# A change to a kernel

A Trainium2 kernel in raw Bass. Each change is traced through the code before it is run; then its result is given, and at the end why.

## The inputs

From the reference program:

~~~python
D_MODEL = 1024
BATCH = 1
SEQ = 1024
DEPTH = 1
CHUNK = 64
Q_BLOCK = 128
PLE_DIM = 256
D_FF = 4 * D_MODEL
EPS = 1e-6
GLA_HEADS = 4
GLA_DK = D_MODEL // 16
GLA_DV = D_MODEL // 8
GLA_GATE_RANK = 16
GLA_TAU = 16.0
GLA_WIDTH = GLA_HEADS * GLA_DV
MLA_HEADS = 8
MLA_NOPE = 64
MLA_ROPE = 32
MLA_V = 64
MLA_QK = MLA_NOPE + MLA_ROPE
MLA_Q_RANK = 256
MLA_KV_RANK = 128
MLA_WIDTH = MLA_HEADS * MLA_V
ROPE_THETA = 10000.0
D_MIX = GLA_WIDTH + MLA_WIDTH
IN_SPLITS = (GLA_HEADS * GLA_DK, GLA_HEADS * GLA_DK, GLA_WIDTH, GLA_GATE_RANK,
             GLA_WIDTH, MLA_Q_RANK, MLA_KV_RANK, MLA_ROPE)
D_IN = (GLA_HEADS * GLA_DK * 2 + GLA_WIDTH * 2 + GLA_GATE_RANK
        + MLA_Q_RANK + MLA_KV_RANK + MLA_ROPE)
POOL_WINDOWS = (2, 4, 8, 16)
N_POOL_GROUPS = len(POOL_WINDOWS)
POOL_WIDTH = D_MODEL // 2
POOL_GC = POOL_WIDTH // N_POOL_GROUPS
HEAD_DIM = 64
N_Q_HEADS = (D_MODEL // 2) // HEAD_DIM
N_KV_HEADS = 2
GROUP = N_Q_HEADS // N_KV_HEADS
WINDOW = 128
BLOCK = 128
def setup_inputs(seed=0):
    out = dict(first_inputs(seed))
    for name, value in second_inputs(seed + 1).items():
        if name != "x":
            out[name + "_2"] = value
    return out
def setup_inputs(seed=0):
    import zlib
    import numpy as np
    out = dict(_drawn_inputs(seed))
    spreads = {}
    factors = {'gla_gate_b': 2.89,
     'mla_q_norm': 6.879,
     'mla_kv_norm': 3.632,
     'qk_norm_q': 6.492,
     'qk_norm_k': 6.408,
     'ple_norm': 14.731,
     'b_ple_gate': 14.937,
     'b_in_2': 4.556,
     'attn_sinks_2': 8.0,
     'gla_gate_w2': 3.274,
     'gla_out_norm': 3.25}
    for name, (base, spread) in spreads.items():
        noise = np.random.default_rng([zlib.crc32(name.encode()), seed]).standard_normal(out[name].shape)
        drawn = base * np.exp(spread * noise) if base else spread * noise
        out[name] = __import__('jax').numpy.asarray(drawn.astype(out[name].dtype))
    for name, factor in factors.items():
        out[name] = (out[name] * factor).astype(out[name].dtype)
    return out
~~~

## The kernel

This version passes the check below. Parts that the changes do not touch are left out, as marked.

~~~python
import math
from contextlib import ExitStack
import concourse.bass as bass
import numpy as np
from concourse import mybir
F32 = mybir.dt.float32
F32R = mybir.dt.float32r
I32 = mybir.dt.int32
ACT = mybir.ActivationFunctionType
ALU = mybir.AluOpType
AX_X = mybir.AxisListType.X
P = 128
S = 1024
D = 1024
DT = D // P
HALF = 512
# ... lines 17 to 19 left out
GH, GDK, GDV, GRANK = 4, 64, 128, 16
NCH = S // CHUNK
MH, NOPE, ROPE, QKD = 8, 64, 32, 96
LEVELS = [32, 16, 8, 4, 2, 1]
PIECES = [(qt, c0, min((qt + 1) * P - c0, HALF)) for qt in range(WIN) for c0 in range(0, (qt + 1) * P, HALF)]
PIECES_T = [(half, kt, max(half * HALF, kt * P), (half + 1) * HALF - max(half * HALF, kt * P))
            for half in range(2) for kt in range(4 * half + 4)]
HD, NQ, NKV = 64, 8, 2
POOL_W = (2, 4, 8, 16)
NEG = -1e30
B_PP, B_WIN, B_WOUT, B_MLP1 = 0, 2, 18, 26
B_GATE, B_WIN2, B_MRG, B_WO2, B_MLP2, B_END = 90, 98, 108, 132, 140, 204
O_PP, O_WIN, O_WOUT, O_UP1, O_H1, O_GATE, O_WIN2, O_Y, O_WO2, O_UP2, O_H2 = (
    0, 2, 10, 18, 26, 58, 66, 74, 82, 90, 98)
C_ATTN, C_MLP, C_PLE, C_BPLE, C_MIXPRE, C_MIXPOST, C_MLPPRE, C_MLPPOST = range(0, 64, 8)
C_BIN, C_POOLS, C_GATEB, C_GOUT, C_QN, C_KVN, C_QKQ, C_QKK, C_SINK = 64, 90, 94, 96, 97, 99, 100, 101, 102
NCOL = 110
def build(nc, t):
    ctx = ExitStack()
    with ctx:
        base = (nc.sbuf_base + 31) // 32 * 32
        nc.bump_sbuf(int(207.75 * 1024) + base - nc.sbuf_base)
        def at(name, shape, kb, dt=F32):
            return nc.alloc_sbuf_tensor_at(name, shape, dt, offset=base + int(kb * 1024))
        def sem(name):
            return ctx.enter_context(nc.semaphore(name))
        XB, PB, QB_, WB, TB, RB, CB = 0, 32, 96, 160, 184, 192, 204
        X = at("X", [P, DT, S], XB)
        opP_hi, opP_lo = at("opP_hi", [P, DT, S], PB, F32R), at("opP_lo", [P, DT, S], PB + 32, F32R)
        opQ_hi, opQ_lo = at("opQ_hi", [P, DT, S], QB_, F32R), at("opQ_lo", [P, DT, S], QB_ + 32, F32R)
# ... lines 50 to 56 left out
        ident = at("ident", [P, P], CB + 0.5)
        col = at("col", [P, NCOL], CB + 1)
        small = at("small", [P, 64], CB + 1.5)
# ... lines 60 to 63 left out
        Z = at("Z", [P, 16, S], QB_)
        VT = at("VT", [P, WIN, 512], XB)
        Bc, E = at("Bc", [P, 2, S], XB + 16), at("E", [P, 2, S], XB + 24)
        KE = [at("KE0", [P, 2, S], TB), at("KE1", [P, 2, S], QB_ + 32)]
# ... lines 68 to 75 left out
        QX = at("QX", [P, 2, S], PB + 40)
        SQG = at("SQG", [P, 2, S], PB + 48)
        decay = small[:, 8:40]
        head_root = [KE[h // 2][:, h % 2, :] for h in range(GH)]
        head_gate = [E[:, 0, :], E[:, 1, :], Bc[:, 0, :], Bc[:, 1, :]]
        LSQ = at("LSQ", [P, 3, S], XB)
        LRT = at("LRT", [P, 2, S], XB + 16)
        QK = at("QK", [P, 2, 2, S], XB)
        SQ = at("SQ", [P, 2, S], XB + 16)
        SW = at("SW", [P, 2, S], XB + 24)
        RR = at("RR", [P, 2, S], PB)
        CT, SN = at("CT", [P, S], PB + 8), at("SN", [P, S], PB + 12)
        PT = at("PT", [P, 4, HALF], PB + 32)
        VA = at("VA", [P, 2, WIN, P], PB + 40)
# ... lines 90 to 105 stand in the diff
        O2 = at("O2", [P, 512], QB_ + 61)
        S2 = at("S2", [P, NQ, 256], QB_)
# ... lines 108 to 114 stand in the diff
        m8, e8, d8, r8 = (small[:, 48 + 0:56], small[:, 56:64], small[:, 8:16], small[:, 16:24])
        nm8 = small[:, 24:32]
        Xre = at("Xre", [P, DT, S], PB + 32)
        ps = ctx.enter_context(nc.psum_tensor("ps", [P, 8, HALF], F32))
        def banks(a, n):
            return ps[:, a:a + n, :].rearrange("p a b -> p (a b)")
# ... lines 121 to 123 left out
        operand_hi, operand_ready = sem("operand_hi"), sem("operand_ready")
        sq_done, ssq_done, stat_done, r_done = sem("sq_done"), sem("ssq_done"), sem("stat_done"), sem("r_done")
        x_landed = [sem(f"x_landed{k}") for k in range(DT)]
        x_back = [sem("x_back0"), sem("x_back1")]
        p_landed, cst_landed, ones_set = sem("p_landed"), sem("cst_landed"), sem("ones_set")
        pp_mm, pp_evac, pp_spilled = sem("pp_mm"), sem("pp_evac"), sem("pp_spilled")
        act_step, dve_step, pool_step = sem("act_step"), sem("dve_step"), sem("pool_step")
        relu_sq = sem("relu_sq")
        pp_back, gated, pp_used, x_upd = sem("pp_back"), sem("gated"), sem("pp_used"), sem("x_upd")
        y_stored = sem("y_stored")
        g = {n: sem("gla_" + n) for n in (
# ... lines 135 to 145 stand in the diff
        class Link:
            def __init__(self, eng, steps):
                self.eng, self.steps, self.n = eng, steps, 0
            def __call__(self, ins):
                ins.then_inc(self.steps, 1)
                self.n += 1
                self.eng.wait_ge(self.steps, self.n)
        def tile(ap, n):
            return ap[:, n, :] if isinstance(n, int) else ap[:, bass.ds(n, 1), :].rearrange("p a b -> p (a b)")
        def stream(eng, b0, n, body, n0=0):
            with eng.Fori(0, n // 2) as i:
                for j in range(2):
                    body(i * 2 + (b0 + j), i + b0 // 2, i * 2 + (n0 + j), j)
        block = ctx.enter_context(nc.Block())
        @block.sync
        def _(sp):
# ... lines 162 to 169 left out
            def head_weights(h, slot):
                if not isinstance(h, int) or h >= 2:
                    sp.wait_ge(m["job"], h * 12 - 20)
                sp.dma_start(wq_h[:, slot, :], t["w_uq"][bass.ds(h * P, P), :]).then_inc(m[f"w{slot}"], 16)
                sp.dma_start(wk_h[:, slot, :], t["w_uk"][bass.ds(h * P, P), :]).then_inc(m[f"w{slot}"], 16)
            def swap(h, slot):
                sp.wait_ge(m["nrm"], h * 2 + 2)
                if not isinstance(h, int) or h >= 1:
                    sp.wait_ge(m["rope"], h)
                sp.dma_start(SW[64:80, :, :], QK[80:96, slot, :, :]).then_inc(m["swap"], 16)
                sp.dma_start(SW[80:96, :, :], QK[64:80, slot, :, :]).then_inc(m["swap"], 16)
# ... lines 181 to 202 left out
        def _(pool):
            link = Link(pool, pool_step)
            pool.dma_start(col[:, :], t["cols"]).then_inc(cst_landed, 16)
            pool.dma_start(ident[:, :], t["ident"]).then_inc(cst_landed, 16)
            pool.dma_start(p_f[:, :, :], t["pT"].rearrange("(k p) n -> p k n", p=P)).then_inc(p_landed, 16)
            for k in range(DT):
# ... lines 209 to 216 left out
            pool.dma_start(gw2[0:GRANK, :], t["gw2"]).then_inc(g["w2"], 16)
            pool.dma_start(lmask[:, :, :], t["lmask"]).then_inc(g["consts"], 16)
            pool.dma_start(dmask[:, :], t["dmask"]).then_inc(g["consts"], 16)
            pool.wait_ge(stat_done, 1)
            link(pool.memset(reset[:, :], 1.0))
# ... lines 222 to 233 stand in the diff
            pool.wait_ge(m["consts"], 2)
            pool.memset(VA[:, 1, :, 0:64], 1.0).then_inc(m["consts"], 1)
            pool.wait_ge(m["consts"], 3)
# ... lines 237 to 243 stand in the diff
                    .then_inc(m["swn"], 1)
            pool.wait_ge(pp_spilled, 16)
            pool.wait_ge(operand_ready, O_H1 + 32)
            pool.dma_start(T[:, 1, :], t["pp_spill"][0:P, :]).then_inc(pp_back, 16)
            with pool.Fori(1, DT) as i:
# ... lines 249 to 251 left out
            pool.wait_ge(x_upd, DT)
            pool.dma_start(t["x_spill"].rearrange("(k p) n -> p k n", p=P), X[:, :, :]).then_inc(s["spill"], 16)
            pool.wait_ge(mm_done, B_WIN2)
            pool.dma_start(tabC[:, :], t["tabC"]).then_inc(s["consts"], 16)
            pool.dma_start(tabS[:, :], t["tabS"]).then_inc(s["consts"], 16)
# ... lines 257 to 275 stand in the diff
            for k in range(DT):
                pool.dma_start(Xre[:, k, :], t["x_spill"][k * P:(k + 1) * P, :]).then_inc(x_landed[k], 16)
            pool.wait_ge(s["mt"], DT)
            pool.dma_start(t["x_spill"].rearrange("(k p) n -> p k n", p=P), X[:, :, :]).then_inc(x2_spilled, 16)
            pool.wait_ge(x2_spilled, 16)
            pool.wait_ge(mm_done, B_MLP2 + 56)
            for k in range(DT):
                pool.dma_start(Xre[:, k, :], t["x_spill"][k * P:(k + 1) * P, :]).then_inc(x_landed[k], 16)
            for k in range(DT):
                pool.wait_ge(fin, k + 1)
                pool.dma_start(t["out"][k * P:(k + 1) * P, :], X[:, k, :]).then_inc(y_stored, 16)
            pool.wait_ge(y_stored, 16 * DT)
        @block.scalar
        def _(act):
            link = Link(act, act_step)
            def w_high(b, turn, slot):
# ... lines 292 to 294 left out
                act.activation(w_hi[:, slot, :], w_stage[:, slot, :], ACT.Copy).then_inc(w_hi_done, 1)
            def settle(done=ones_set, value=4):
                act.wait_ge(done, value)
# ... lines 298 to 301 left out
            def square(src, norm, n, waited=False):
                if not waited:
                    square_free(norm, n)
                act.activation(sqs[:, :], src, ACT.Square).then_inc(sq_done, 1)
            def one(ap, n):
                return ap[:, n:n + 1] if isinstance(n, int) else ap[:, bass.ds(n, 1)]
            def high(hi, src, cbase, n):
                settle()
                act.activation(tile(hi, n), src, ACT.Copy, scale=one(col, n + cbase)).then_inc(operand_hi, 1)
# ... lines 311 to 318 left out
            for k in range(2):
                act.activation(p_hi[:, k, :], p_f[:, k, :], ACT.Copy).then_inc(operand_hi, 1)
# ... lines 321 to 388 left out
            def evacuate(h, slot, j):
                bank, half = 6 + j % 2, slice(j % 2 * HALF, (j % 2 + 1) * HALF)
                act.wait_ge(m["job"], h * 12 + (j + 1))
                if j < 4:
                    rows = QKD if j < 2 else NOPE
# ... lines 394 to 413 left out
            def head(h, slot, more):
# ... lines 415 to 424 left out
            act.sem_inc(m["exp"], 2)
# ... lines 426 to 433 left out
            act.sem_inc(m["jev"], 2)
# ... lines 435 to 481 left out
            def gate_step(b, turn, n, slot):
# ... lines 483 to 485 left out
                act.activation(T[:, 0, :], T[:, 0, :], ACT.Sigmoid, bias=one(col, n + C_BPLE)).then_inc(gated, 1)
# ... lines 487 to 492 left out
            def win2_step(b, turn, n, slot):
                next_high(b, turn, slot)
                act.wait_ge(evac_done, b + 1)
                settle()
                act.activation(tile(Z2, n), tile(Z2, n), ACT.Identity, bias=one(col, n + C_BIN)).then_inc(s["z"], 1)
            stream(act, B_WIN2, 10, win2_step)
            act.wait_ge(s["spill"], 16)
            for gi in range(4):
                act.wait_ge(s["pmm"], gi + 1)
                act.activation(X[:, gi, :], banks(2 * (gi % 2), 2), ACT.Copy,
                               scale=col[:, C_POOLS + gi:C_POOLS + gi + 1]).then_inc(s["y"], 1)
            for w in range(2):
                act.wait_ge(s["vtr"], w + 1)
                act.activation(vpad[:, 1 + 4 * w:5 + 4 * w, :].rearrange("p a b -> p (a b)"), ps[:, 4 + w, :], ACT.Copy)\
                   .then_inc(s["vtc"], 1)
            act.wait_ge(s["rope"], 2)
            act.wait_ge(r_done, 4)
            def blocks_in(n, slot):
                if not isinstance(n, int) or n >= 2:
                    act.wait_ge(s["qk"], n - 1)
                cols = bass.ds(n * P, P)
# ... lines 514 to 561 stand in the diff
                    act.wait_ge(mm_done, B_WO2)
                act.activation(opQ_hi[:, k, :], X[:, k, :], ACT.Copy).then_inc(operand_hi, 1)
            def wo2_step(b, turn, n, slot):
                next_high(b, turn, slot)
                act.wait_ge(evac_done, b + 1)
                square(tile(X, n), 4, n)
            act.wait_ge(operand_ready, O_UP2)
            stream(act, B_WO2, 8, wo2_step)
            inverse_root(4, B_MLP2)
            for k in range(DT):
                act.wait_ge(s["mt"], k + 1)
                high(opP_hi, X[:, k, :], C_MLPPRE, k)
                square(X[:, k, :], 5, k)
            act.wait_ge(s["mt"], DT)
# ... lines 576 to 588 left out
        def _(v):
            link = Link(v, dve_step)
# ... lines 591 to 598 left out
            def low(hi, lo, src, count, n, cbase=None):
                v.wait_ge(operand_hi, n + (count + 1))
                h = tile(hi, n).bitcast(F32)
                if cbase is None:
                    ins = v.tensor_tensor(tile(lo, n), src, h, ALU.subtract)
                else:
                    ins = v.scalar_tensor_tensor(tile(lo, n), src, one(col, n + cbase), h, ALU.mult, ALU.subtract)
                ins.then_inc(operand_ready, 1)
# ... lines 607 to 637 left out
            v.tensor_tensor(LSQ[:, 0, :], LSQ[:, 0, :], LSQ[:, 1, :], ALU.add).then_inc(m["lat"], 1)
# ... lines 639 to 684 left out
            def states(pr):
                v.wait_ge(g["upd"], pr + 1)
                for c in range(NCH - 1):
# ... lines 688 to 690 left out
                    v.scalar_tensor_tensor(ST8[:, pr, c + 1, :], ST8[:, pr, c, :], decay[:, pr * NCH + c:pr * NCH + c + 1],
                                           u, ALU.mult, ALU.add).then_inc(g["states"], 1)
            def exponents(lv):
# ... lines 694 to 702 left out
                v.tensor_tensor(En[:, :, 1, :], Bn[:, :, 1, :], mid, ALU.subtract).then_inc(g["lexp"], 1)
                v.tensor_tensor(En[:, :, 0, :], mid, Bn[:, :, 0, :], ALU.subtract).then_inc(g["lexp"], 1)
            def factors(lv):
# ... lines 706 to 713 left out
                v.scalar_tensor_tensor(QE[lv % 2][:, :].rearrange("p (n l) -> p n l", l=size), qn[:, :, 1, :],
                                       GDK ** -0.5, En[:, :, 1, :], ALU.mult, ALU.mult).then_inc(g["lq"], 1)
                v.tensor_tensor(KE[lv % 2][:, :, :], k_t, E[:, :, :], ALU.mult).then_inc(g["lk"], 1)
# ... lines 717 to 734 left out
                    factors(lv + 1)
                merge(lv, 1)
                if lv == 0:
                    states(1)
            for h in range(GH):
# ... lines 740 to 753 stand in the diff
            link(v.tensor_scalar(kf[rows, :], ang[rows, :], 1.0 / (2 * math.pi), None, ALU.mult))
            link(v.tensor_copy(ki[rows, :], kf[rows, :]))
            link(v.tensor_copy(kf[rows, :], ki[rows, :]))
            c1 = 6.28125
            c2 = float(np.float32(np.round((2 * math.pi - c1) * 2 ** 20) / 2 ** 20))
            c3 = 2 * math.pi - c1 - c2
            for c in (c1, c2, c3):
# ... lines 761 to 769 stand in the diff
                    qk = QK[0:QKD, slot, a, :]
                    gain = col[0:QKD, C_QKQ + a:C_QKQ + a + 1]
                    v.scalar_tensor_tensor(qk, qk, gain, RR[0:QKD, a, :], ALU.mult, ALU.mult).then_inc(m["nrm"], 1)
            def rotate(h, slot):
# ... lines 774 to 779 stand in the diff
                v.tensor_tensor(qk, qk, SW[rows, :, :], ALU.add).then_inc(m["rope"], 1)
            def maximum(h, u):
                qt, c0, width = PIECES[u]
                sc = ps[:, u % 2, 0:width]
                v.wait_ge(m["scores"], h * 12 + (u + 1))
                if c0 + width == (qt + 1) * P:
                    v.memset(sc[0:64, width - 64:width], NEG).then_inc(m["corner"], 1)
                    v.wait_ge(m["corner"], h * 8 + (qt + 1))
                dst = mx8[:, qt:qt + 1] if c0 == 0 else mxb[:, qt - 4:qt - 3]
                v.tensor_reduce(dst, sc, AX_X, ALU.max).then_inc(m["red"], 1)
            def output(h, n, slot, half):
                o, sums = slice(64 * slot, 64 * slot + 64), slice(64 - 64 * slot, 128 - 64 * slot)
                v.wait_ge(m["pv"], h * 12 + (8 if half == 0 else 16))
                v.wait_ge(m["ofree"], h * 2 + (2 + half))
                v.reciprocal(T[o, half, 0:HALF], ps[sums, 4 + half, :]).then_inc(m["inv"], 1)
                v.wait_ge(m["inv"], h * 2 + (1 + half))
                dst = Z[o, 8 + n, half * HALF:(half + 1) * HALF] if isinstance(n, int) else \
                    Z[o, bass.ds(n + 8, 1), half * HALF:(half + 1) * HALF].rearrange("p a b -> p (a b)")
                v.tensor_tensor(dst, ps[o, 4 + half, :], T[o, half, 0:HALF], ALU.mult).then_inc(m["ofree"], 1)
            def head(h, n, n_before, slot, first, more):
                for u in range(12):
                    maximum(h, u)
                    if u == 3:
                        v.wait_ge(m["red"], h * 12 + 6)
                        v.sem_inc(m["mx"], 1)
# ... lines 805 to 807 left out
                v.tensor_tensor(mx8[:, 4:8], mx8[:, 4:8], mxb, ALU.max).then_inc(m["mx"], 1)
# ... lines 809 to 813 left out
            v.sem_inc(m["red"], 2)
            v.sem_inc(m["ofree"], 2)
            v.wait_ge(m["lat"], 4)
            normalise(0, 0)
            rotate(0, 0)
            for k in range(4):
                v.wait_ge(operand_hi, O_WOUT + k + 1)
                v.tensor_tensor(opP_lo[:, 4 + k, :], Z[:, 12 + k, :], opP_hi[:, 4 + k, :].bitcast(F32), ALU.subtract)\
                 .then_inc(operand_ready, 1)
# ... lines 823 to 875 left out
            def acc_down(b, turn, n, slot):
                next_low(b, turn, slot)
                v.wait_ge(mm_done, b + 1)
                v.tensor_tensor(tile(X, n), tile(X, n), banks(2 * slot, 2), ALU.add).then_inc(evac_done, 1)
            def first_down(b, turn, n, slot):
                next_low(b, turn, slot)
                v.wait_ge(mm_done, b + 1)
                v.tensor_copy(tile(X, n), banks(2 * slot, 2)).then_inc(evac_done, 1)
# ... lines 884 to 893 left out
            def gate_step(b, turn, n, slot):
                next_low(b, turn, slot)
                v.wait_ge(mm_done, b + 1)
                v.tensor_tensor(T[:, 0, :], banks(2 * slot, 2), R[:, :], ALU.mult).then_inc(evac_done, 1)
                v.wait_ge(gated, n + 1)
                v.wait_ge(pp_back, n * 16 + 16)
                v.tensor_tensor(T[:, 0, :], T[:, 0, :], T[:, 1, :], ALU.mult).then_inc(pp_used, 1)
                v.wait_ge(pp_used, n + 1)
                v.tensor_tensor(tile(X, n), tile(X, n), T[:, 0, :], ALU.add).then_inc(x_upd, 1)
                v.wait_ge(x_upd, n + 1)
                low(opP_hi, opP_lo, tile(X, n), O_WIN2, n, C_MIXPRE)
                add_square(3, n)
            stream(v, B_GATE, 8, gate_step)
            v.wait_ge(r_done, 4)
            v.wait_ge(mm_done, B_WIN2)
            def win2_step(b, turn, n, slot):
# ... lines 910 to 918 stand in the diff
                while step < width:
                    dst = T[:, slot, :]
                    v.tensor_copy(dst[:, 0:step], src[:, 0:step]).then_inc(dve_step, 1)
                    link.n += 1
                    link(v.tensor_tensor(dst[:, step:S], src[:, step:S], src[:, 0:S - step], ALU.add))
# ... lines 924 to 948 stand in the diff
                mk = mask2[:, 0 if first else 1, :]
                v.scalar_tensor_tensor(S2[:, :, :], banks(0, 4).rearrange("p (h k) -> p h k", k=256), HD ** -0.5,
                                       bc(mk.unsqueeze(1), [P, NQ, 256]), ALU.mult, ALU.add).then_inc(s["sc"], 1)
                v.wait_ge(s["sc"], n * 5 + 1)
                v.tensor_reduce(m8, S2[:, :, :], AX_X, ALU.max).then_inc(s["sc"], 1)
                v.wait_ge(s["sc"], n * 5 + 2)
                v.tensor_tensor(m8, m8, sink, ALU.max).then_inc(s["sc"], 1)
                v.wait_ge(s["sc"], n * 5 + 3)
# ... lines 957 to 986 stand in the diff
                    o = 3 * j + 2
                    b = i * 6 + (B_MRG + o)
                    next_low(b, None, o % 2)
                    v.wait_ge(mm_done, b + 1)
                    v.wait_ge(s["sig"], n * 2 + 2)
                    v.tensor_tensor(T[:, 0, :], T[:, 0, :], banks(4, 2), ALU.mult).then_inc(s["ptmp"], 1)
                    v.tensor_tensor(T[:, 1, :], T[:, 1, :], banks(6, 2), ALU.mult).then_inc(s["ptmp"], 1)
# ... lines 994 to 999 stand in the diff
            zero_squares(4)
            def wo2_step(b, turn, n, slot):
                next_low(b, turn, slot)
                v.wait_ge(mm_done, b + 1)
                v.tensor_copy(tile(X, n), banks(2 * slot, 2)).then_inc(evac_done, 1)
                add_square(4, n)
            stream(v, B_WO2, 8, wo2_step)
# ... lines 1007 to 1009 left out
            for k in range(DT):
                v.scalar_tensor_tensor(X[:, k, :], X[:, k, :], col[:, C_MIXPOST + k:C_MIXPOST + k + 1], R[:, :],
                                       ALU.mult, ALU.mult).then_inc(dve_step, 1)
                link.n += 1
                v.wait_ge(dve_step, link.n)
                v.wait_ge(x_landed[k], 32)
                v.tensor_tensor(X[:, k, :], X[:, k, :], Xre[:, k, :], ALU.add).then_inc(s["mt"], 1)
                v.wait_ge(s["mt"], k + 1)
                low(opP_hi, opP_lo, X[:, k, :], O_UP2, k, C_MLPPRE)
                add_square(5, k)
            def down2():
# ... lines 1021 to 1026 left out
                v.tensor_tensor(X[:, 7, :], X[:, 7, :], banks(2, 2), ALU.add).then_inc(evac_done, 1)
# ... lines 1028 to 1031 left out
            for k in range(DT):
# ... lines 1033 to 1035 left out
                v.tensor_tensor(X[:, k, :], X[:, k, :], Xre[:, k, :], ALU.add).then_inc(fin, 1)
        @block.tensor
        def _(pe):
            def product(psum, wslot, wcols, hi, lo, ks, ready=None, by_tile=False):
                for x, k in enumerate(ks):
                    if ready is not None:
                        pe.wait_ge(operand_ready, ready(k))
# ... lines 1043 to 1180 left out
            def job(g):
# ... lines 1182 to 1207 left out
            def scores_of(h, slot, u):
                qt, c0, width = PIECES[u]
# ... lines 1210 to 1221 left out
            def scores_t(h, slot, more, u):
                half, kt, q0, width = PIECES_T[u]
# ... lines 1224 to 1232 left out
            def values(h, slot, u):
                half, kt, q0, width = PIECES_T[u]
# ... lines 1235 to 1240 left out
            def head(h, slot, more):
# ... lines 1242 to 1256 left out
            pe.sem_inc(m["pv"], 4)
            for j in range(10):
                make(0, 0, j)
            pe.wait_ge(m["job"], 10)
            pe.sem_inc(m["job"], 2)
# ... lines 1262 to 1266 left out
            pe.wait_ge(m["exp"], 12 * MH + 2)
# ... lines 1268 to 1282 left out
            for gi in range(4):
                pe.wait_ge(s["pool"], gi + 1)
                if gi >= 2:
                    pe.wait_ge(s["y"], gi - 1)
# ... lines 1287 to 1289 left out
                mm.then_inc(s["pmm"], 1)
            pe.wait_ge(s["z"], 10)
            for w in range(2):
                for x in range(4):
                    mm = pe.transpose(ps[:, 4 + w, x * P:(x + 1) * P], Z2[:, 9, (4 * w + x) * P:(4 * w + x + 1) * P], ident[:, :])
                mm.then_inc(s["vtr"], 1)
            pe.wait_ge(s["vtc"], 2)
            pe.wait_ge(s["zero"], 2)
            pe.wait_ge(s["y"], 4)
            def scores2(n, slot):
                pe.wait_ge(s["blk"], n * 2 + 2)
                if not isinstance(n, int) or n >= 1:
                    pe.wait_ge(s["sc"], n * 5 - 4)
                for par in range(2):
                    for i in range(4):
                        h = 4 * par + i
# ... lines 1306 to 1327 stand in the diff
                        mm = pe.matmul(ps[:, 7, h * HD:(h + 1) * HD], PT2[:, h, kt, :],
# ... lines 1329 to 1347 stand in the diff
                        o = 3 * j + q
                        b = i * 6 + (B_MRG + o)
                        dense(opP_hi, opP_lo, None)(b, None, None, o % 2)
                    o = 3 * j + 2
                    b = i * 6 + (B_MRG + o)
                    pe.wait_ge(w_lo_done, b + 1)
                    pe.wait_ge(s["mrg"], i * 2 + (j + 1))
                    product(4, o % 2, wcols, opQ_hi, opQ_lo, range(4), lambda k: O_Y + k + 1)
                    product(6, o % 2, lambda x: wcols(x + 4), opQ_hi, opQ_lo, range(4, 8), lambda k: O_Y + k + 1)\
                        .then_inc(mm_done, 1)
            stream(pe, B_WO2, 8, dense(opQ_hi, opQ_lo, lambda k: O_WO2 + k + 1))
            statistic(4)
            mlp(B_MLP2, 5, opP_hi, opP_lo, O_UP2, opQ_hi, opQ_lo, O_H2)
            statistic(6)
def _layout(i):
    c = np.ascontiguousarray
    f = {k: np.asarray(v) for k, v in i.items()}
    def blocks(w):
# ... lines 1366 to 1368 left out
    q, k, v, low, r, cq, ckv, kr = np.split(w_in, np.cumsum([256, 256, 512, 16, 512, 256, 128]), axis=1)
    z = np.zeros((D, 48), np.float32)
    misc = np.concatenate([low, z, kr, z[:, :32]], axis=1)
# ... lines 1372 to 1377 left out
        for gi in range(4):
# ... lines 1379 to 1387 left out
    stream = np.concatenate(
# ... lines 1389 to 1405 left out
    ukv = f["mla_w_ukv"][0].reshape(P, 8, 2, 64)
    tok = np.arange(P)
    lmask = np.zeros((P, len(LEVELS), CHUNK), np.int32)
    for lv, size in enumerate(LEVELS):
        tt = np.concatenate([np.arange(n * 2 * size + size, (n + 1) * 2 * size) for n in range(P // (2 * size))])
        lmask[:, lv] = (tok[:, None] // (2 * size) == tt[None] // (2 * size)) & (tok[:, None] % (2 * size) < size)
    inv = (10000.0 ** (-np.arange(0, 32, 2, dtype=np.float32) / np.float32(32))).astype(np.float32)
    inv2 = (500000.0 ** (-np.arange(0, 16, 2, dtype=np.float32) / np.float32(16))).astype(np.float32)
    a2 = (np.arange(S, dtype=np.float32)[None] * inv2[:, None]).astype(np.float32)
    tabC, tabS = np.ones((P, S), np.float32), np.zeros((P, S), np.float32)
    for o in (0, 64):
        tabC[o:o + 8] = tabC[o + 8:o + 16] = np.cos(a2)
        tabS[o:o + 8], tabS[o + 8:o + 16] = -np.sin(a2), np.sin(a2)
    rel = tok[:, None] + P - np.arange(256)[None]
    band = (rel >= 0) & (rel < 128)
    mask2 = np.stack([np.where(band & (np.arange(256) >= P)[None], 0, NEG), np.where(band, 0, NEG)], 1).astype(np.float32)
    icnt = np.stack([1.0 / np.minimum(np.arange(16) + 1, w) for w in POOL_W]).astype(np.float32)
    return {
# ... lines 1424 to 1431 stand in the diff
        "icnt": c(np.broadcast_to(icnt[None], (P, 4, 16))), "w_pool": c(f["w_pool_2"][0].transpose(1, 0, 2)),
    }
def kernel(**inputs):
    import concourse.bacc as bacc
    from concourse.bass_utils import run_bass_kernel_spmd as run
# ... lines 1437 to 1446 left out
~~~

## The check

Each version is built for the chip and then run in the instruction-level simulator with its race detector on. The run must end, and the outputs must be finite and agree with the reference within bounds. A version can fail by a data race, a semaphore race, a deadlock, NaN or inf, wrong values, a read of memory that it has not written, or a refusal by the build. The simulator fills memory that was never written with NaN and refuses most reads of bytes that still belong to an earlier tile.

## Change 1, to the kernel above

~~~diff
--- before.py
+++ after.py
@@ -90,16 +90,15 @@
         wq_h = at("wq_h", [P, 2, 192], RB)
         wk_h = at("wk_h", [P, 2, 64], RB + 1.5)
         wv_m = at("wv_m", [P, 512], RB + 2)
-        freq = at("freq", [P, 1], QB_ + 20)
-        sgn = at("sgn", [P, 1], QB_ + 20.03125)
+        freq = small[:, 52:53]
         mrow = at("mrow", [P, P], QB_ + 20.5)
-        pos_i = at("pos_i", [P, S], QB_ + 24, I32)
-        ang, kf, ki = at("ang", [P, S], XB + 16), at("kf", [P, S], XB + 20), at("ki", [P, S], XB + 24, I32)
+        pos_i = at("pos_i", [P, S], XB + 28, I32)
+        ang, kf, ki = at("ang", [P, S], PB + 56), at("kf", [P, S], PB + 60), at("ki", [P, S], XB + 24, I32)
         mx8 = small[:, 40:48]
         mxb = small[:, 48:52]
         Z2 = at("Z2", [P, 10, S], QB_)
         tabC, tabS = at("tabC", [P, S], QB_ + 40), at("tabS", [P, S], QB_ + 44)
-        swq = at("swq", [P, 4, S], QB_)
+        swq = at("swq", [P, 4, S], XB + 16)
         swk = at("swk", [P, S], QB_ + 48)
         kpad = at("kpad", [P, P + S], QB_ + 52)
         vpad = at("vpad", [P, WIN + 1, P], QB_ + 56.5)
@@ -108,7 +107,7 @@
         P2 = at("P2", [P, NQ, 256], QB_ + 8)
         PT2 = at("PT2", [P, NQ, 2, P], QB_ + 40)
         kb2 = at("kb2", [P, 2, 256], QB_ + 48)
-        mask2 = at("mask2", [P, 2, 256], QB_ + 50)
+        mask2 = at("mask2", [P, 2, 256], TB)
         qb2 = at("qb2", [P, 2, 4, P], RB + 8)
         wpool = at("wpool", [P, 4, P], RB + 4)
         icnt = at("icnt", [P, 4, 16], CB + 1.75)
@@ -135,11 +134,11 @@
             "consts", "w2", "logit", "lin", "soft", "cum", "exps", "kdec", "ln", "tr", "trc", "upd", "states",
             "lexp", "lq", "lk", "lmm", "lcp", "out", "oraw", "sq", "nst", "rn", "sig", "gated", "fin")}
         m = {n: sem("mla_" + n) for n in (
-            "w0", "w1", "wv", "misc", "consts", "stat", "r", "lat", "tab", "angle", "sin", "job", "jev", "sq", "rr", "nrm",
+            "w0", "w1", "wv", "misc", "consts", "stat", "r", "lat", "angle", "sin", "job", "jev", "sq", "rr", "nrm",
             "swap", "swn", "rope", "scores", "corner", "red", "mx", "st", "exp", "pv", "inv", "ofree", "krot", "ln")}
         s = {n: sem("swa_" + n) for n in (
-            "consts", "z", "pool", "ptmp", "pmm", "y", "vtr", "vtc", "zero", "swap", "rope", "blk", "qk", "sc", "mx",
-            "exp", "den", "tra", "tca", "trb", "tcb", "pv", "on", "otr", "otc", "spill", "sig", "mrg", "mt")}
+            "consts", "z", "pool", "ptmp", "pmm", "y", "vtr", "vtc", "zero", "swap", "rope", "swn", "blk", "qk", "sc", "mx",
+            "exp", "den", "tra", "tca", "pv", "on", "otr", "otc", "spill", "sig", "mrg", "mt")}
         fin, x2_spilled = sem("fin"), sem("x2_spilled")
         def bc(ap, shape):
             return ap.to_broadcast(shape)
@@ -222,12 +221,10 @@
             pool.memset(reset[:, :].rearrange("p (c k) -> p c k", k=CHUNK)[:, :, 0:1], 0.0).then_inc(g["cum"], 1)
             pool.wait_ge(evac_done, B_WOUT)
             pool.dma_start(wv_m[:, :], t["w_uv"]).then_inc(m["wv"], 16)
-            pool.wait_ge(g["out"], GH)
+            pool.dma_start(freq[64:96, :], t["freq"]).then_inc(m["misc"], 16)
             pool.wait_ge(g["gated"], GH)
+            pool.dma_start(pos_i[64:96, :], t["positions"].partition_broadcast(ROPE)).then_inc(m["misc"], 16)
             pool.wait_ge(g["fin"], GH)
-            pool.dma_start(freq[64:96, :], t["freq"]).then_inc(m["misc"], 16)
-            pool.dma_start(sgn[64:96, :], t["sgn"]).then_inc(m["misc"], 16)
-            pool.dma_start(pos_i[64:96, :], t["positions"].partition_broadcast(ROPE)).then_inc(m["misc"], 16)
             pool.memset(QK[96:97, :, 1, :], -1.0).then_inc(m["consts"], 1)
             pool.wait_ge(m["consts"], 1)
             pool.memset(VA[:, 0, :, 64:128], 1.0).then_inc(m["consts"], 1)
@@ -237,7 +234,7 @@
             pool.memset(mrow[0:1, 0:64], 0.0).then_inc(m["consts"], 1)
             pool.wait_ge(m["consts"], 4)
             pool.memset(mrow[0:1, 64:128], NEG).then_inc(m["consts"], 1)
-            pool.wait_ge(m["tab"], 2)
+            pool.wait_ge(m["sin"], 2)
             with pool.Fori(0, MH) as h:
                 pool.wait_ge(m["swap"], h * 32 + 32)
                 pool.tensor_tensor(SW[64:96, :, :], SW[64:96, :, :], bc(SN[64:96, :].unsqueeze(1), [ROPE, 2, S]), ALU.mult)\
@@ -257,19 +254,22 @@
             pool.dma_start(icnt[:, :, :], t["icnt"]).then_inc(s["consts"], 16)
             pool.wait_ge(r_done, 4)
             pool.dma_start(wpool[:, :, :], t["w_pool"]).then_inc(s["consts"], 16)
+            pool.wait_ge(s["spill"], 16)
             pool.memset(kpad[:, 0:P], 0.0).then_inc(s["zero"], 1)
             pool.memset(vpad[:, 0, :], 0.0).then_inc(s["zero"], 1)
             pool.memset(swk[:, :], 0.0).then_inc(s["zero"], 1)
-            pool.wait_ge(s["pool"], 4)
-            pool.wait_ge(s["pmm"], 4)
             pool.memset(swq[:, :, :], 0.0).then_inc(s["zero"], 1)
             pool.wait_ge(s["zero"], 4)
-            pool.wait_ge(s["z"], 9)
-            for a in (0, 64):
-                for u, v in ((a, a + 8), (a + 8, a)):
-                    pool.dma_start(swq[u:u + 8, :, :], Z2[v:v + 8, 4:8, :]).then_inc(s["swap"], 16)
-                    pool.dma_start(swk[u:u + 8, :], Z2[v:v + 8, 8, :]).then_inc(s["swap"], 16)
-            pool.wait_ge(s["rope"], 2)
+            for z, sw, tiles in ((8, swq[:, :, :], slice(4, 8)), (9, swk[:, :].unsqueeze(1), slice(8, 9))):
+                pool.wait_ge(s["z"], z)
+                for a in (0, 64):
+                    for u, v in ((a, a + 8), (a + 8, a)):
+                        pool.dma_start(sw[u:u + 8], Z2[v:v + 8, tiles, :]).then_inc(s["swap"], 16)
+            pool.wait_ge(s["swap"], 128)
+            pool.wait_ge(s["consts"], 64)
+            for sw, n in ((swq[:, :, :], 4), (swk[:, :].unsqueeze(1), 1)):
+                pool.tensor_tensor(sw, sw, bc(tabS[:, :].unsqueeze(1), [P, n, S]), ALU.mult).then_inc(s["swn"], 1)
+            pool.wait_ge(s["pool"], 4)
             pool.dma_start(mask2[:, :, :], t["mask2"]).then_inc(s["consts"], 16)
             pool.wait_ge(mm_done, B_WO2)
             pool.wait_ge(s["spill"], 16)
@@ -514,48 +514,60 @@
                 settle()
                 act.activation(qb2[:, slot, :, :], Z2[:, 4:8, cols], ACT.Copy).then_inc(s["blk"], 1)
                 act.activation(kb2[:, slot, :], kpad[:, bass.ds(n * P, 2 * P)], ACT.Copy).then_inc(s["blk"], 1)
-            def attend(n, slot, more):
-                if more:
-                    blocks_in(n + 1, 1 - slot)
+            def weights(n):
                 act.wait_ge(s["mx"], n + 1)
                 if not isinstance(n, int) or n >= 1:
-                    act.wait_ge(s["trb"], n)
+                    act.wait_ge(s["tra"], n * 4)
                     act.wait_ge(s["den"], n)
                 for h in range(NQ):
                     act.activation(P2[:, h, :], S2[:, h, :], ACT.Exp, bias=nm8[:, h:h + 1], accum_out=d8[:, h:h + 1])\
                        .then_inc(s["exp"], 1)
                 act.activation(e8, m8, ACT.Exp).then_inc(s["exp"], 1)
-                for name, half in (("tra", 0), ("trb", 1)):
-                    act.wait_ge(s[name], n + 1)
-                    if half == 0 and (not isinstance(n, int) or n >= 1):
+            def attend(n, slot, more, blocks):
+                for q in range(4):
+                    act.wait_ge(s["tra"], n * 4 + (q + 1))
+                    if q == 0 and (not isinstance(n, int) or n >= 1):
                         act.wait_ge(s["pv"], n)
-                    act.activation(PT2[:, 4 * half:4 * half + 4, :, :].rearrange("p a b c -> p (a b c)"), banks(4, 2), ACT.Copy)\
-                       .then_inc(s["tca" if half == 0 else "tcb"], 1)
+                    act.activation(PT2[:, 2 * q:2 * q + 2, :, :].rearrange("p a b c -> p (a b c)"), ps[:, 4 + q % 2, :],
+                                   ACT.Copy).then_inc(s["tca"], 1)
+                if more:
+                    weights(n + 1)
+                if blocks:
+                    blocks_in(n + 2, slot)
                 act.wait_ge(s["otr"], n + 1)
                 settle()
                 act.activation(X[:, 4:8, bass.ds(n * P, P)], ps[:, 6, :].rearrange("p (a b) -> p a b", a=4), ACT.Copy)\
                    .then_inc(s["otc"], 1)
             blocks_in(0, 0)
-            attend(0, 0, True)
+            blocks_in(1, 1)
+            weights(0)
             with act.Fori(0, 3) as i:
-                attend(i * 2 + 1, 1, True)
-                attend(i * 2 + 2, 0, True)
-            attend(7, 1, False)
-            act.wait_ge(s["y"], 4)
-            act.wait_ge(s["otc"], 8)
-            for k in range(DT):
+                attend(i * 2, 0, True, True)
+                attend(i * 2 + 1, 1, True, True)
+            attend(6, 0, True, False)
+            attend(7, 1, False, False)
+            def split_y(k):
+                if k == 0:
+                    act.wait_ge(s["y"], 4)
+                if k == 4:
+                    act.wait_ge(s["otc"], 8)
                 act.activation(opQ_hi[:, k, :], X[:, k, :], ACT.Copy).then_inc(operand_hi, 1)
-            act.wait_ge(operand_ready, O_WO2)
-            with act.Fori(0, 4) as i:
+            def merged(i, first):
                 for j in range(2):
                     for q in range(3):
                         o = 3 * j + q
                         next_high(i * 6 + (B_MRG + o), i * 3 + (B_MRG + o) // 2, o % 2)
+                        if first and o < 2:
+                            for k in range(4 * o, 4 * o + 4):
+                                split_y(k)
                         if q < 2:
                             act.wait_ge(evac_done, i * 6 + (B_MRG + o + 1))
                             settle()
                             act.activation(T[:, q, :], T[:, q, :], ACT.Sigmoid,
                                            bias=one(col, i * 2 + (C_BIN + 10 + 8 * q + j))).then_inc(s["sig"], 1)
+            merged(0, True)
+            with act.Fori(1, 4) as i:
+                merged(i, False)
             for k in range(DT):
                 act.wait_ge(s["mrg"], k + 2)
                 if k == 0:
@@ -740,14 +752,7 @@
                 gr = Z[:, 12 + h, :]
                 v.wait_ge(g["sig"], h + 1)
                 v.tensor_tensor(gr, gr, head_gate[h], ALU.mult).then_inc(g["gated"], 1)
-            for h in range(GH):
-                o, gr = Z[:, 4 + h, :], Z[:, 12 + h, :]
-                v.wait_ge(g["rn"], h + 1)
-                link(v.scalar_tensor_tensor(o, o, col[:, C_GOUT:C_GOUT + 1], head_root[h], ALU.mult, ALU.mult))
-                v.wait_ge(g["gated"], h + 1)
-                v.tensor_tensor(gr, gr, o, ALU.mult).then_inc(g["fin"], 1)
-            v.wait_ge(m["misc"], 48)
-            v.wait_ge(m["job"], 10)
+            v.wait_ge(m["misc"], 32)
             rows = slice(64, 96)
             link(v.tensor_copy(ang[rows, :], pos_i[rows, :]))
             link(v.tensor_scalar(ang[rows, :], ang[rows, :], freq[rows, :], None, ALU.mult))
@@ -761,9 +766,12 @@
                 link(v.scalar_tensor_tensor(ang[rows, :], kf[rows, :], -c, ang[rows, :], ALU.mult, ALU.add))
             pi32 = float(np.nextafter(np.float32(math.pi), np.float32(0)))
             v.tensor_scalar(ang[rows, :], ang[rows, :], pi32, -pi32, ALU.min, ALU.max).then_inc(m["angle"], 1)
-            v.wait_ge(m["sin"], 2)
-            v.tensor_scalar(SN[rows, :], SN[rows, :], sgn[rows, :], None, ALU.mult).then_inc(m["tab"], 1)
-            v.sem_inc(m["tab"], 1)
+            for h in range(GH):
+                o, gr = Z[:, 4 + h, :], Z[:, 12 + h, :]
+                v.wait_ge(g["rn"], h + 1)
+                link(v.scalar_tensor_tensor(o, o, col[:, C_GOUT:C_GOUT + 1], head_root[h], ALU.mult, ALU.mult))
+                v.wait_ge(g["gated"], h + 1)
+                v.tensor_tensor(gr, gr, o, ALU.mult).then_inc(g["fin"], 1)
             def normalise(h, slot):
                 v.wait_ge(m["rr"], h + 1)
                 for a in range(2):
@@ -774,6 +782,8 @@
                 qk = QK[rows, slot, :, :]
                 v.wait_ge(m["nrm"], h * 2 + 2)
                 v.wait_ge(m["swap"], h * 32 + 32)
+                if isinstance(h, int) and h == 0:
+                    v.wait_ge(m["sin"], 2)
                 v.tensor_tensor(qk, qk, bc(CT[rows, :].unsqueeze(1), [ROPE, 2, S]), ALU.mult).then_inc(m["angle"], 1)
                 v.wait_ge(m["angle"], h + 2)
                 v.wait_ge(m["swn"], h + 1)
@@ -910,9 +920,8 @@
                 next_low(b, turn, slot)
                 v.wait_ge(mm_done, b + 1)
                 v.tensor_tensor(tile(Z2, n), banks(2 * slot, 2), R[:, :], ALU.mult).then_inc(evac_done, 1)
-            stream(v, B_WIN2, 10, win2_step)
-            v.wait_ge(s["consts"], 64)
-            for gi, width in enumerate(POOL_W):
+            def pooled(gi):
+                width = POOL_W[gi]
                 v.wait_ge(s["z"], gi + 1)
                 u = Z2[:, gi, :]
                 src, step, slot = u, 1, 0
@@ -924,25 +933,33 @@
                     src, step, slot = dst, step * 2, 1 - slot
                 head = T[:, slot, 0:16]
                 link(v.tensor_tensor(head, src[:, 0:16], icnt[:, gi, :], ALU.mult))
-                link(v.scalar_tensor_tensor(src[:, 16:S], src[:, 16:S], 1.0 / width, u[:, 16:S], ALU.mult, ALU.subtract))
-                link(v.tensor_tensor(src[:, 0:16], head, u[:, 0:16], ALU.subtract))
-                v.tensor_copy(u, src).then_inc(s["pool"], 1)
+                v.tensor_tensor(u[:, 0:16], head, u[:, 0:16], ALU.subtract).then_inc(dve_step, 1)
+                link.n += 1
+                v.scalar_tensor_tensor(u[:, 16:S], src[:, 16:S], 1.0 / width, u[:, 16:S], ALU.mult, ALU.subtract)\
+                 .then_inc(s["pool"], 1)
                 v.wait_ge(s["pool"], gi + 1)
-            for a, (z, sw) in enumerate(((Z2[:, 4:8, :], swq[:, :, :]), (Z2[:, 8:9, :], swk[:, :].unsqueeze(1)))):
-                n = 4 if a == 0 else 1
-                v.wait_ge(s["swap"], 128)
-                v.tensor_tensor(sw, sw, bc(tabS[:, :].unsqueeze(1), [P, n, S]), ALU.mult).then_inc(dve_step, 1)
-                link.n += 1
-                link(v.tensor_tensor(z, z, bc(tabC[:, :].unsqueeze(1), [P, n, S]), ALU.mult))
-                if a == 0:
-                    v.tensor_tensor(z, z, sw, ALU.add).then_inc(s["rope"], 1)
-                else:
-                    v.wait_ge(s["zero"], 1)
-                    v.tensor_tensor(kpad[:, P:P + S], Z2[:, 8, :], swk[:, :], ALU.add).then_inc(s["rope"], 1)
+                v.wait_ge(dve_step, link.n)
+            for n in range(0, 10, 2):
+                if n:
+                    if n == 2:
+                        v.wait_ge(s["consts"], 64)
+                    pooled(n // 2 - 1)
+                for j in range(2):
+                    win2_step(B_WIN2 + n + j, None, n + j, j)
+            v.wait_ge(s["swap"], 128)
+            q_z = Z2[:, 4:8, :]
+            v.wait_ge(s["z"], 9)
+            v.tensor_tensor(Z2[:, 8, :], Z2[:, 8, :], tabC[:, :], ALU.mult).then_inc(dve_step, 1)
+            link.n += 1
+            link(v.tensor_tensor(q_z, q_z, bc(tabC[:, :].unsqueeze(1), [P, 4, S]), ALU.mult))
+            v.wait_ge(s["swn"], 1)
+            v.tensor_tensor(q_z, q_z, swq[:, :, :], ALU.add).then_inc(s["rope"], 1)
+            v.wait_ge(s["swn"], 2)
+            v.tensor_tensor(kpad[:, P:P + S], Z2[:, 8, :], swk[:, :], ALU.add).then_inc(s["rope"], 1)
             v.wait_ge(s["rope"], 2)
             v.wait_ge(s["consts"], 80)
             sink = col[:, C_SINK:C_SINK + NQ]
-            def attend(n, slot, first):
+            def shift(n, first):
                 v.wait_ge(s["qk"], n + 1)
                 if not isinstance(n, int) or n >= 1:
                     v.wait_ge(s["exp"], n * 9)
@@ -957,30 +974,38 @@
                 v.tensor_scalar(nm8, m8, -1.0, None, ALU.mult).then_inc(s["sc"], 1)
                 v.wait_ge(s["sc"], n * 5 + 4)
                 v.tensor_tensor(m8, sink, m8, ALU.subtract).then_inc(s["mx"], 1)
+            def reciprocals(n):
                 v.wait_ge(s["exp"], n * 9 + 9)
+                if not isinstance(n, int) or n >= 1:
+                    v.wait_ge(s["on"], n)
                 v.tensor_tensor(r8, d8, e8, ALU.add).then_inc(s["sc"], 1)
                 v.wait_ge(s["sc"], n * 5 + 5)
                 v.reciprocal(r8, r8).then_inc(s["den"], 1)
+            def output2(n):
                 v.wait_ge(s["den"], n + 1)
                 v.wait_ge(s["pv"], n + 1)
                 if not isinstance(n, int) or n >= 1:
                     v.wait_ge(s["otr"], n)
                 v.tensor_tensor(O2[:, :].rearrange("p (h d) -> p h d", d=HD), ps[:, 7, :].rearrange("p (h d) -> p h d", d=HD),
                                 bc(r8.unsqueeze(2), [P, NQ, HD]), ALU.mult).then_inc(s["on"], 1)
-            attend(0, 0, True)
+            shift(0, True)
+            reciprocals(0)
             with v.Fori(0, 7) as i:
-                attend(i + 1, 0, False)
-            v.wait_ge(s["otc"], 8)
-            for k in range(DT):
-                low(opQ_hi, opQ_lo, X[:, k, :], O_Y, k)
+                shift(i + 1, False)
+                output2(i)
+                reciprocals(i + 1)
+            output2(7)
             v.sem_inc(s["mrg"], 1)
-            with v.Fori(0, 4) as i:
+            def merged(i, first):
                 for j in range(2):
                     n = i * 2 + j
                     for q in range(2):
                         o = 3 * j + q
                         b = i * 6 + (B_MRG + o)
                         next_low(b, None, o % 2)
+                        if first and o < 2:
+                            for k in range(4 * o, 4 * o + 4):
+                                low(opQ_hi, opQ_lo, X[:, k, :], O_Y, k)
                         v.wait_ge(mm_done, b + 1)
                         v.wait_ge(s["mrg"], n + 1)
                         v.tensor_tensor(T[:, q, :], banks(2 * (o % 2), 2), R[:, :], ALU.mult).then_inc(evac_done, 1)
@@ -994,6 +1019,9 @@
                     v.wait_ge(s["ptmp"], n * 2 + 2)
                     v.sem_inc(evac_done, 1)
                     v.tensor_tensor(tile(X, n), T[:, 0, :], T[:, 1, :], ALU.add).then_inc(s["mrg"], 1)
+            merged(0, True)
+            with v.Fori(1, 4) as i:
+                merged(i, False)
             v.wait_ge(s["mrg"], DT + 1)
             for k in range(DT):
                 low(opQ_hi, opQ_lo, X[:, k, :], O_WO2, k)
@@ -1306,22 +1334,28 @@
                         mm = pe.matmul(banks(0, 4)[:, h * 256:(h + 1) * 256], qb2[64 * par:64 * par + 64, slot, i, :],
                                        kb2[64 * par:64 * par + 64, slot, :], start=True, stop=True)
                 mm.then_inc(s["qk"], 1)
-            def attend(n, slot, more):
-                pe.wait_ge(s["exp"], n * 9 + 9)
-                for name, done, half in (("tra", "tcb", 0), ("trb", "tca", 1)):
-                    if half == 1:
-                        pe.wait_ge(s[done], n + 1)
-                    elif not isinstance(n, int) or n >= 1:
-                        pe.wait_ge(s[done], n)
-                    for h in range(4 * half, 4 * half + 4):
-                        for kt in range(2):
-                            mm = pe.transpose(banks(4, 2)[:, ((h % 4) * 2 + kt) * P:((h % 4) * 2 + kt + 1) * P],
-                                              P2[:, h, kt * P:(kt + 1) * P], ident[:, :])
-                    mm.then_inc(s[name], 1)
+            def outputs_t(n):
+                pe.wait_ge(s["on"], n + 1)
+                if not isinstance(n, int) or n >= 1:
+                    pe.wait_ge(s["otc"], n)
+                for f in range(4):
+                    mm = pe.transpose(ps[:, 6, f * P:(f + 1) * P], O2[:, f * P:(f + 1) * P], ident[:, :])
+                mm.then_inc(s["otr"], 1)
+            def attend(n, slot, first, more):
                 if more:
                     scores2(n + 1, 1 - slot)
-                pe.wait_ge(s["tcb"], n + 1)
-                if not isinstance(n, int) or n >= 1:
+                if not first:
+                    outputs_t(n - 1)
+                pe.wait_ge(s["exp"], n * 9 + 9)
+                for q in range(4):
+                    if not first or q >= 2:
+                        pe.wait_ge(s["tca"], n * 4 + (q - 1))
+                    for x in range(4):
+                        mm = pe.transpose(ps[:, 4 + q % 2, x * P:(x + 1) * P], P2[:, 2 * q + x // 2, x % 2 * P:(x % 2 + 1) * P],
+                                          ident[:, :])
+                    mm.then_inc(s["tra"], 1)
+                pe.wait_ge(s["tca"], n * 4 + 4)
+                if not first:
                     pe.wait_ge(s["on"], n)
                 for h in range(NQ):
                     for kt in range(2):
@@ -1329,19 +1363,14 @@
                                        vpad[:, bass.ds(n + kt, 1), (h // 4) * HD:(h // 4 + 1) * HD].rearrange("p a b -> p (a b)"),
                                        start=(kt == 0), stop=(kt == 1))
                 mm.then_inc(s["pv"], 1)
-                pe.wait_ge(s["on"], n + 1)
-                if not isinstance(n, int) or n >= 1:
-                    pe.wait_ge(s["otc"], n)
-                for f in range(4):
-                    mm = pe.transpose(ps[:, 6, f * P:(f + 1) * P], O2[:, f * P:(f + 1) * P], ident[:, :])
-                mm.then_inc(s["otr"], 1)
             scores2(0, 0)
-            attend(0, 0, True)
+            attend(0, 0, True, True)
             with pe.Fori(0, 3) as i:
-                attend(i * 2 + 1, 1, True)
-                attend(i * 2 + 2, 0, True)
-            attend(7, 1, False)
-            pe.wait_ge(s["otc"], 8)
+                attend(i * 2 + 1, 1, False, True)
+                attend(i * 2 + 2, 0, False, True)
+            attend(7, 1, False, False)
+            outputs_t(7)
+            pe.wait_ge(s["sc"], 40)
             with pe.Fori(0, 4) as i:
                 for j in range(2):
                     for q in range(2):
@@ -1424,8 +1453,8 @@
         "w_stream": c(stream), "xT": c(f["x"][0].T), "pT": c(f["p"][0, 0].T), "cols": c(cols),
         "ident": np.eye(P, dtype=np.float32), "lmask": lmask,
         "dmask": (np.eye(P) * GDK ** -0.5).astype(np.float32), "gw2": c(f["gla_gate_w2"][0]),
-        "w_uv": c(ukv[:, :, 1].reshape(P, 512)), "freq": np.tile(inv, 2)[:, None],
-        "sgn": np.repeat(np.float32([-1, 1]), 16)[:, None], "positions": c(f["positions"][0].astype(np.int32)),
+        "w_uv": c(ukv[:, :, 1].reshape(P, 512)), "freq": np.concatenate([-inv, inv])[:, None],
+        "positions": c(f["positions"][0].astype(np.int32)),
         "w_uq": c(f["mla_w_uq"][0].reshape(2, P, 8, 96).transpose(2, 1, 0, 3).reshape(8 * P, 192)),
         "w_uk": c(ukv[:, :, 0].transpose(1, 0, 2).reshape(8 * P, 64)),
         "tabC": tabC, "tabS": tabS, "mask2": mask2,
~~~

### Trace

1. Hunks in order.
 - Buffers: `freq` to `small[:, 52:53]`; `pos_i` to XB+28; `ang`, `kf` to PB+56, PB+60; `swq` to XB+16; `mask2` to TB; `sgn` removed.
 - Semaphores: `tab`, `trb`, `tcb` removed, `swn` added to `s`.
 - Pool: freq/positions loads earlier, `g["out"]` wait dropped; `m["sin"]` replaces `m["tab"]`; `swq`/`swk` zeroed after `spill`, swap loads split, sine product moved to Pool.
 - Act: `weights`/`attend` split, PSUM banks 4 and 5 in quarters, `split_y` inside `merged`.
 - Vector: angle chain before the `fin` loop; `pooled` interleaved with `win2_step`; `shift`, `reciprocals`, `output2`; `low` inside `merged`.
 - PE: `outputs_t` delayed by one block, four transposes groups, `s["sc"]` 40.
 - Host: `freq` carries the sign.

2. Sign folding. `np.concatenate([-inv, inv])` gives 32 rows; rows 64 to 79 get the negative angle. Cosine is even and sine odd, so SN carries -sin, +sin, as `sgn` = [-1 x16, +1 x16] did. The rounding by an int conversion is symmetric unless it truncates; even then the residue is antisymmetric. The cosine's code is unseen, but a cosine made by a shift of pi/2 must handle both signs of `ang`, clamped to [-pi, pi], which the old range already covered. Closed.

3. `freq` at column 52 of `small`: `mxb` is 48:52, so 52 is past it; `m8` 48:56 belongs to the later attention. `decay` is 8:40, `mx8` 40:48. `e8` is 56:64. The load is partitions 64:96, and `v.wait_ge(m["misc"], 32)` counts two loads of 16. Closed, left-out users of `small` aside.

4. `pos_i` at XB+28..32 is tile 1 of E (XB+24..32): `head_gate[1]`. `ki` at XB+24..28 is E tile 0, `head_gate[0]`. Are the gates read before being overwritten? Pool waits `g["gated"]` at GH before the positions load, and the Vector chain starts after `misc` 32, thus after all four gate products. `ang`, `kf` at PB+56 and PB+60 lie under SQG (PB+48..56)? SQG is [P,2,S], 8 KiB, ending PB+56, so they begin right after it. QX is PB+40..48. What sat at PB+56..64 in lines 68 to 75 is left out. VA is PB+40..48. `CT`, `SN` are PB+8..16, written by Act after `angle`; their wait lines are left out. The old order had `fin` before `angle`, and `CT`/`SN` writes could overlap GLA buffers there; the readers of PB+8..16 at that time are in left-out lines, so no fault is shown.

5. `fin` ordering. `QK[96:97]` memset at XB still waits `fin`. The dropped `g["out"]` wait preceded `gated` and `fin`; `fin` needs `rn`, which needs outputs. `freq` load needs neither. `m["job"]`>=10 was dropped before `ang`; previously it guarded XB+16..28 or the angle buffers against Vector. `ang`'s new place is not a job output: jobs land in QK (XB..16) and others. `SQ` at XB+16..24 and `SW` at XB+24..32: SW is written by `swap` after `nrm`, which Vector issues after the angle chain has run through linked steps; the last `ki` read is linked. Closed.

6. `sin`: Pool waits `m["sin"]`>=2, the count the Vector used. `rotate` at h=0 waits it too. `m["angle"]`: the clamp adds 1, then rotate h adds and waits h+2. Unchanged.

7. `swq` at XB+16..32 is X tiles 4 to 7. Is X free? Pool waits `s["spill"]` 16 before zeroing, so X was stored. `pooled` writes T and Z2 only; Act writes X tiles 0 to 3 as y; X tiles 4 to 7 get attention outputs by `otc`, after `rope`>=2 on Act. Vector reads `swq` for the first rope add, completed by that wait. Closed. `kpad`, `vpad`, `swk` at QB+48..61 after `spill`: Z2 is QB..40; opQ from gate's era ended as `mm_done` B_WIN2 was passed earlier on Pool. Closed.

8. Swap loads. `z` 8 covers tiles 0 to 7 in order, `z` 9 tile 8. Count: 8 loads of 16 = 128. Pool's products wait `swap` 128 and `consts` 64: tabC, tabS, icnt, wpool = 64. Vector's tabC product overwrites Z2 after `swap` 128, so the loads have read. Engine reads: Pool in SBUF, legal. `swn` 1 and 2 order the adds; sw instruction 2 waiting is unneeded, since the data are disjoint. `kpad[:, P:]` is disjoint from the zeroed columns, and `zero` 4 was waited by Pool before `swap`.

9. `mask2` at TB..TB+2. TB holds T (RB is 8 KiB later), as `KE0` is TB. T is `T[:, 0, 0:512]` floats. Pool waits `s["pool"]` 4 before the load. The last `pooled` reads T in the instruction incrementing `pool`, and the earlier `head` read increments `dve_step`; the `u[:, 0:16]` subtraction reads T slot `head` and completes on `dve_step`, not `pool`. Which slot? gi=3, width 16: steps 1,2,4,8 go to slots 0,1,0,1; after, slot=0, so `head` is T[:, 0, 0:16], exactly under mask2. Does `pool` 4 cover that read? Vector is strict FIFO and the next instruction starts on the drain, so the earlier finishes before; a completion-ordered in-order engine gives that order by the increment of the later one. Closed on queue order. Next T write: `merged`, after attention, where `mrg` 1 follows `output2(7)`; `shift(7)` read mask2 on Vector itself. Act writes T only after `evac_done`. Closed.

10. `pooled` writes in place. `u[:, 0:16]` reads `head` linked; the second reads u[16:], disjoint. `src[:, 0:16]` is no longer altered. In iteration n=2, `pooled(0)` waits `z` 1, incremented by Act after `evac_done` B_WIN2+1, already issued. T: previous contents from gate_step were consumed. `next_low(B_WIN2 + n + j, None, j)` takes turn None; `merged` already passes None with integers, so that is an accepted form. `consts` 64 needs Pool's wpool after `r_done` 4, no cycle. Pool's swap waits `z` 8, from Vector n=6 evacuations. PE slot banks: `pmm` uses banks 2*(gi%2), after win2 on PE. No cycle.

11. Attention counts. PE `tra`: 4n+q+1. For q, `tca` >= 4n+q-1: the bank 4+q%2 last copied is global index 4n+q-2, count 4n+q-1. First block q=2 needs 1. Right. Act block 0 q=0 waits `tra` 1. `PT2` rewrite for n≥1 waits `pv` n. Then `weights(n+1)` waits `mx` n+2, `tra` 4(n+1), `den` n+1: P2 free. `exp` 9n. Vector: shift(n+1) waits `qk` n+2 from PE scores2, issued at start of attend(n). `scores2(n+1)` waits `sc` 5(n+1)-4 = 5n+1. Banks 0 to 3 read done. Good.

12. `sc` numbering. shift(i+1) waits `sc` 5(i+1)+1 after its add; reciprocals(i) brought 5i+5 earlier. Order shift(1), output2(0), reciprocals(1): block 1 gets 4 then 1. Consistent. S2 overwrite waits `exp` 9(n+1), and m8 overwrite also after e8's read. `nm8` likewise. r8 overwrite waits `on` n. `d8` overwrite by weights(n+1) waits `den` n+1, after the add. But `sc` is met out of phase? The first op of `reciprocals` brings 5n+5, and its `v.reciprocal` waits 5n+5. Fine.

13. Cycle test: PE attend(1): scores2(2) needs `sc` 6 and `blk` 6. `blk` for block 2 comes from Act attend(0) after weights(1), which needs `mx` 2, from shift(1), needing `qk` 2, given by attend(0). Then outputs_t(0) needs `on` 1 from output2(0): `pv` 1 from PE attend(0). Act's attend(0) waits `otr` 1, from outputs_t(0), after blocks_in(2). blocks_in(2) waits `qk` n-1=1. For n+2 general, block n+2 reuses the slot of n: `qk` n+1. Good. attend(1) `exp` 18 from weights(1). `on` 1 before bank 7. output2(n) waits `otr` n for O2. Last: attend(6) no blocks; 0..5 load 2..7. Closed.

14. Ending: PE waits `sc` 40 instead of `otc` 8. Merge group products for o=0,1 use banks 0 to 3, read last by shift(7) at `sc` 36; 40 suffices. o=2 uses banks 4 to 7: bank 7 is read last by output2(7), whose `on` 8 PE waits in outputs_t(7), and operand `O_Y+k+1`; `operand_ready` for k=4..7 follows `operand_hi`, which follows `otc` 8. Bank 4/5 copies done by `pv` 8; bank 6 by `otc`. Yet product(4) first waits O_Y+1..4 only, banks 4 and 5, already free. Closed.

15. `split_y` writes opQ_hi (QB..32) over S2, P2 (QB..16) and Z2. Act k=0..3 waits only `y` 4, after attend(7), whose `otr` 8 implies all reads done; Z2 and P2 reads precede. opQ_lo at QB+32..64 covers PT2, kb2, kpad, vpad, O2 at QB+61. Vector `low` k=7 writes QB+60..64 over O2 after `operand_hi`, hence after `otr` 8. k=2 (QB+40) writes PT2, read by `pv` 8. All ordered.

16. Deadlock in merged: Act next_high for o=0 then split 0..3; o=1 next_high then 4..7 after evac of o=0? Order: q=0: next_high, split, wait evac 1. Vector q=0: next_low, low 0..3, mm_done, evac. Matching. Old `operand_ready` O_WO2 wait removed; opQ_hi is rewritten later after `mm_done` B_WO2 on Act. next_high weights have their own counters. X tile overwrites by `mrg` adds: tile 0 at j=0 q=2, after low 0..7 on Vector read X, and Act's copies are finished by `operand_hi`. T as Act's gate: mask2 long read. Closed.

17. Weighing: no fault found. The riskiest new access is mask2 over T slot 0, closed by `pool.wait_ge(s["pool"], 4)` with Vector's in-order queue, followed by the early angle chain beside unseen PB+56 users. The forecast is a pass.

Verdict before the run: it passes the check (chance of passing: 71 in 100).

### Result

The version passed the check.

## Why change 1 passed

A near version failed with a semaphore race:

~~~text
SemaphoreRace: DVE (I-3720) waits for semaphore $192 swa_consts >= 48, which can be met by Pool (I-413) (incremented it to 16), Pool (I-414) (incremented it to 32), Pool (I-415) (incremented it to 48) and also by Pool (I-414) (incremented it to 32), Pool (I-415) (incremented it to 48), Pool (I-417) (incremented it to 64): on hardware the wait may pass after either.
~~~

From that version to this one:

~~~diff
--- before.py
+++ after.py
@@ -108,5 +108,5 @@
         PT2 = at("PT2", [P, NQ, 2, P], QB_ + 40)
         kb2 = at("kb2", [P, 2, 256], QB_ + 48)
-        mask2 = at("mask2", [P, 2, 256], QB_ + 50)
+        mask2 = at("mask2", [P, 2, 256], TB)
         qb2 = at("qb2", [P, 2, 4, P], RB + 8)
         wpool = at("wpool", [P, 4, P], RB + 4)
@@ -270,4 +270,5 @@
             for sw, n in ((swq[:, :, :], 4), (swk[:, :].unsqueeze(1), 1)):
                 pool.tensor_tensor(sw, sw, bc(tabS[:, :].unsqueeze(1), [P, n, S]), ALU.mult).then_inc(s["swn"], 1)
+            pool.wait_ge(s["pool"], 4)
             pool.dma_start(mask2[:, :, :], t["mask2"]).then_inc(s["consts"], 16)
             pool.wait_ge(mm_done, B_WO2)
@@ -942,5 +943,5 @@
                 if n:
                     if n == 2:
-                        v.wait_ge(s["consts"], 48)
+                        v.wait_ge(s["consts"], 64)
                     pooled(n // 2 - 1)
                 for j in range(2):
~~~

The easiest break is the shared counter `s["consts"]`. Pool starts the `tabC`, `tabS`, `icnt` and `wpool` loads on it, 16 each, and `pooled` first needs `icnt`. The near version waited for 48. Its message says that 48 can be met by I-413, I-414 and I-415, or by I-414, I-415 and I-417, so three landed loads do not say which three. By code order they are likely `tabC` (I-413), `tabS` (I-414), `icnt` (I-415) and `wpool` (I-417). Both sets that the message names then hold `icnt`, and the second leaves out `tabC`; that another set of three could leave out `icnt` is inferred. The DMA page gives the same reason: DMAs finish independently, and loads in flight on one semaphore can fill each other's count.

`v.wait_ge(s["consts"], 64)` needs all four. The fifth load, `mask2`, cannot lend its 16: Pool starts it only after its own `pool.wait_ge(s["consts"], 64)`. The later wait for 80 is again the full total.

The same edit moves `mask2` from QB_+50, inside `swk` (QB_+48 to QB_+52), to TB, likely over `T[:, 0, 0:512]` (the line that places `T` is left out). With the old `rope` wait gone, the near version likely let that load meet Vector's read of `swk` (not run alone). At TB, `pool.wait_ge(s["pool"], 4)` holds it until the last pooling step.

The trace in hindsight. The forecast was right. Steps 8 and 9 decided it: the four loads sum to 64, and `mask2` over `T` waits for `pool` 4. Steps 8 and 10 took 64 only as a total and a cycle check; that a smaller count could be met by other loads was not seen.

Step 9 is false in "the next instruction starts on the drain": the VectorE page adds that a next op that is not held starts earlier. The 16-column read is issued first and the queue is in order; the simulator reported no race there, which settles nothing about the chip.

Step 2 is off in "symmetric unless it truncates": truncation toward zero is symmetric too, so its conclusion stands. Step 10 took `next_low` with turn None and an integer as already in use, but the old loop passed a Fori value, and the integer call `merged(0, True)` is new in this change.

Steps 2, 4, 5 and 10 rested on left-out lines: the cosine, the users of PB+56 to PB+64 and of PB+8 to PB+16, the old `job` wait, and the body of `next_low`. The pass settles those for the simulator.

To carry over. When a wait moves earlier among loads that share one semaphore, check that its value is the full sum of all loads that can be in flight, and that the next load on it starts only after that sum has been seen.
